# Two-layer attention trunk with pooling, top-k sparse attention and windowed sink attention

A Trainium2 kernel in Tile, and a series of changes to it. Each change is traced through the code, then its result is given.

The kernel runs 512 tokens of width 2048 through two layers: the first mixes causal pooling with top-k sparse attention, the second uses windowed attention with sinks. Weight units are loaded by DMA into the "wr" ring, split by ScalarE and VectorE into high and low float32r parts in "wh" and "wl", and multiplied in three terms, so that TensorE sums them in PSUM. Projections are generators in `queue`; `pump` advances them one K-tile at a time, `tick` fires callbacks set with `later`, and `attend` interleaves these steps with the logits of one head pair and the values of the pair before. Eight PSUM banks are shared as four tags of two ("acc", "S", "T", "O"), and `lay0`, `mix`, `att0` and `lay1` are scoped pools beside the permanent `cst` and `sb`. The written order of each engine's instructions, the generated semaphores and the release of slots after the last reader order all accesses.

## The inputs

The reference program's inputs, by name, type and shape:

~~~text
x: float32 [1, 512, 2048]
rel_bias: float32 [32, 32]
even_norm: float32 [1, 2048]
even_w_in: float32 [1, 2048, 5328]
even_pool_w: float32 [1, 4, 256, 256]
even_pool_scale: float32 [1, 1024]
even_q_gain: float32 [1, 64]
even_k_gain: float32 [1, 64]
even_w_out: float32 [1, 2048, 2048]
odd_norm: float32 [1, 2048]
odd_w_in: float32 [1, 2048, 4608]
odd_q_gain: float32 [1, 64]
odd_k_gain: float32 [1, 64]
odd_sinks: float32 [1, 32]
odd_w_out: float32 [1, 2048, 2048]
~~~

## The kernel

This version passes the check below.

~~~python
import math
from contextlib import ExitStack
import numpy as np
import concourse.bass as bass
import concourse.tile as tile
from concourse import mybir
from concourse.masks import make_identity
from concourse._compat import with_exitstack
F32 = mybir.dt.float32
F32R = mybir.dt.float32r
BF16 = mybir.dt.bfloat16
AF = mybir.ActivationFunctionType
OP = mybir.AluOpType
AX = mybir.AxisListType
P = 128
T = 512
D = 2048
NK = D // P
NT = T // P
EPS = 1e-6
NEG = -1e30
TAKEN = -3e38
TOPK = 128
POOL_W = (2, 4, 8, 16)
E_IN = 5328
O_IN = 4608
P_IN, P_GATE, DQ, DK, D_GATE, IQ, IK = 0, 1024, 2048, 3072, 3200, 4224, 5248
OQ, OK, OG = 0, 2048, 2560
@with_exitstack
def trunk(ctx, tc, x, rel_bias, even_norm, even_w_in, even_pool_w, even_pool_scale, even_q_gain,
          even_k_gain, even_w_out, odd_norm, odd_w_in, odd_q_gain, odd_k_gain, odd_sinks,
          odd_w_out, onehot0, onehot1, out):
    nc = tc.nc
    V, S, G, PE = nc.vector, nc.scalar, nc.gpsimd, nc.tensor
    cst = ctx.enter_context(tc.tile_pool(name="cst", bufs=1))
    sb = ctx.enter_context(tc.tile_pool(name="sb", bufs=2))
    ps = ctx.enter_context(tc.tile_pool(name="ps", bufs=1, space=bass.MemoryType.PSUM))
    dr = ctx.enter_context(tc.tile_pool(name="dr", bufs=1, space=bass.MemoryType.DRAM))
    ctx.enter_context(tc.manual_schedule())
    def bank(tag):
        return ps.tile([P, 512], F32, tag=tag, name=f"ps_{tag}", bufs=2)
    def s2k():
        return sb.tile([P, 512], F32, tag="s2", name="s2", bufs=4)
    def pt():
        return sb.tile([P, 512], F32R, tag="pt", name="pt", bufs=4)
    def ap(a, off, pat):
        return bass.AP(tensor=a.tensor, offset=a.offset + off, ap=pat)
    def rd(t):
        return t.bitcast(F32)
    x2 = x.rearrange("b t d -> (b t) d")
    o2 = out.rearrange("b t d -> (b t) d")
    w_in0 = even_w_in.rearrange("l k c -> (l k) c")
    w_in1 = odd_w_in.rearrange("l k c -> (l k) c")
    w_out0 = even_w_out.rearrange("l k c -> (l k) c")
    w_out1 = odd_w_out.rearrange("l k c -> (l k) c")
    RAW = 3
    loads, raws, parts = [], {}, {}
    done = {"load": 0, "split": 0}
    def plan(view, pieces=1):
        loads.append((view, pieces))
        return len(loads) - 1
    def load_to(n):
        while done["load"] < min(n, len(loads)):
            i = done["load"]
            raw = sb.tile([P, 1024], F32, tag="wr", name="wr", bufs=RAW)
            for view, src in loads[i][0]:
                if src is None:
                    G.memset(view(raw), 0.0)
                else:
                    nc.sync.dma_start(out=view(raw), in_=src)
            raws[i] = raw
            done["load"] += 1
    def split_to(n):
        while done["split"] < min(n, len(loads)):
            i = done["split"]
            load_to(i + 1)
            raw = raws.pop(i)
            hi = sb.tile([P, 1024], F32R, tag="wh", name="wh", bufs=3)
            lo = sb.tile([P, 1024], F32R, tag="wl", name="wl", bufs=3)
            w = 1024 // loads[i][1]
            for c in range(0, 1024, w):
                S.copy(hi[:, c:c + w], raw[:, c:c + w])
                V.tensor_tensor(out=lo[:, c:c + w], in0=raw[:, c:c + w], in1=rd(hi[:, c:c + w]),
                                op=OP.subtract)
            parts[i] = (hi, lo)
            done["split"] += 1
            load_to(i + 1 + RAW)
    def plan_cols(w, ncols, c0, k0):
        return plan([(lambda r: r.rearrange("p (k c) -> p k c", k=8),
                      ap(w, k0 * P * ncols + c0, [[ncols, P], [P * ncols, 8], [1, P]]))])
    def plan_rows(w, ncols, c0, k0):
        return plan([(lambda r: r.rearrange("p (k c) -> p k c", k=2),
                      ap(w, k0 * P * ncols + c0, [[ncols, P], [P * ncols, 2], [1, 512]]))])
    def view(n, k):
        split_to(n + 1)
        return [t.rearrange("p (k c) -> p k c", k=k) for t in parts[n]]
    def mm3(o, wh, wl, xh, xl, start, stop):
        PE.matmul(o, wh, xh, start=start, stop=False)
        PE.matmul(o, wh, xl, start=False, stop=False)
        PE.matmul(o, wl, xh, start=False, stop=stop)
    queue, deferred = [], []
    count = {"queued": 0, "done": 0}
    def col_job(acts, w, ncols, c0, finish, hook=None):
        us = [plan_cols(w, ncols, c0, k0) for k0 in (0, 8)]
        def run():
            acc = bank("acc")
            for k in range(NK):
                hi, lo = view(us[k // 8], 8)
                a = acts[k]
                mm3(acc, hi[:, k % 8, :], lo[:, k % 8, :], a[:, 0, :], a[:, 1, :], k == 0, k == NK - 1)
                if k % 8 == 1:
                    split_to(us[k // 8] + 2)
                if hook:
                    hook(k)
                if k == NK - 1:
                    finish(acc)
                yield
        queue.append(run())
        count["queued"] += NK
    def row_job(acts, w, ncols, c0, banks, finish):
        us = [plan_rows(w, ncols, c0, k0) for k0 in range(0, NK, 2)]
        def run():
            acc = [bank(t) for t in banks]
            for k in range(NK):
                u = view(us[k // 2], 2)
                a = acts[k]
                for i in range(NT):
                    for n, (xx, ww) in enumerate(((0, 0), (1, 0), (0, 1))):
                        PE.matmul(acc[i], a[:, xx, i * P:(i + 1) * P], u[ww][:, k % 2, :],
                                  start=(k == 0 and n == 0), stop=(k == NK - 1 and n == 2))
                if k % 2 == 0:
                    split_to(us[k // 2] + 2)
                if k == NK - 1:
                    finish(acc)
                yield
        queue.append(run())
        count["queued"] += NK
    def tick():
        for d in deferred:
            d[0] -= 1
        while deferred and deferred[0][0] <= 0:
            deferred.pop(0)[1]()
    def pump(n):
        while n > 0 and queue:
            if next(queue[0], "end") == "end":
                queue.pop(0)
                continue
            n -= 1
            count["done"] += 1
            tick()
    def drain():
        while queue:
            pump(1)
        while deferred:
            deferred.pop(0)[1]()
    def later(n, f):
        deferred.append([n, f])
        deferred.sort(key=lambda d: d[0])
    xs = {}
    for c in range(4):
        for i in range(NT):
            xs[i, c] = sb.tile([P, 512], F32, tag="y", name="xs", bufs=16)
    def load_x(c):
        for i in range(NT):
            nc.sync.dma_start(out=xs[i, c], in_=x2[i * P:(i + 1) * P, c * 512:(c + 1) * 512])
    def small_unit(k0):
        v4 = lambda r: r.rearrange("p (k c) -> p k c", k=4)
        return plan([
            (lambda r: v4(r)[:, :, 208:256], None),
            (lambda r: v4(r)[:, :, 0:128], ap(w_in0, k0 * P * E_IN + DK, [[E_IN, P], [P * E_IN, 4], [1, 128]])),
            (lambda r: v4(r)[:, :, 128:208], ap(w_in0, k0 * P * E_IN + IK, [[E_IN, P], [P * E_IN, 4], [1, 80]])),
        ], 4)
    small_us, iq_us = {}, {}
    small_us[0] = small_unit(0)
    iq_us[0, 0] = plan_cols(w_in0, E_IN, IQ, 0)
    small_us[1] = small_unit(4)
    small_us[2] = small_unit(8)
    iq_us[0, 1] = plan_cols(w_in0, E_IN, IQ, 8)
    small_us[3] = small_unit(12)
    load_x(0)
    load_to(2)
    load_x(1)
    load_to(3)
    ident = cst.tile([P, P], F32, name="ident")
    make_identity(nc, ident)
    gain0 = cst.tile([P, NK], F32, name="gain0")
    gain1 = cst.tile([P, NK], F32, name="gain1")
    pscale = cst.tile([P, 8], F32, name="pscale")
    qg0 = cst.tile([P, 1], F32, name="qg0")
    qg1 = cst.tile([P, 1], F32, name="qg1")
    kg0 = cst.tile([P, 64], F32, name="kg0")
    kg1 = cst.tile([P, 64], F32, name="kg1")
    sinks = cst.tile([P, 32], F32, name="sinks")
    relb = cst.tile([33, 32], F32, name="relb")
    nc.scalar.dma_start(out=gain0, in_=ap(even_norm, 0, [[1, P], [P, NK]]))
    def load_constants():
        nc.sync.dma_start(out=gain1, in_=ap(odd_norm, 0, [[1, P], [P, NK]]))
        nc.sync.dma_start(out=pscale, in_=ap(even_pool_scale, 0, [[1, P], [P, 8]]))
        for h in range(2):
            nc.sync.dma_start(out=qg0[h * 64:(h + 1) * 64], in_=ap(even_q_gain, 0, [[1, 64], [1, 1]]))
            nc.sync.dma_start(out=qg1[h * 64:(h + 1) * 64], in_=ap(odd_q_gain, 0, [[1, 64], [1, 1]]))
        nc.sync.dma_start(out=kg0, in_=ap(even_k_gain, 0, [[0, P], [1, 64]]))
        nc.sync.dma_start(out=kg1, in_=ap(odd_k_gain, 0, [[0, P], [1, 64]]))
        nc.sync.dma_start(out=sinks, in_=ap(odd_sinks, 0, [[0, P], [1, 32]]))
        nc.sync.dma_start(out=relb[0:32, :], in_=rel_bias)
        V.tensor_scalar(out=pscale, in0=pscale, scalar1=2.0, scalar2=None, op0=OP.mult)
    mhalf = cst.tile([P, 32], F32, name="mhalf")
    G.memset(mhalf, -0.5)
    halves = cst.tile([P, 2], F32, name="halves")
    G.memset(halves, 0.0)
    G.memset(halves[0:64, 0:1], 1.0)
    G.memset(halves[64:128, 1:2], 1.0)
    ones1 = cst.tile([P, 1], F32, name="ones1")
    G.memset(ones1, 1.0)
    G.memset(relb, 1.0)
    cinv = cst.tile([P, 4, 16], F32, name="cinv")
    cnt = cst.tile([P, 16], F32, name="cnt")
    G.iota(cnt, pattern=[[1, 16]], base=1, channel_multiplier=0, allow_small_or_imprecise_dtypes=True)
    for g, w in enumerate(POOL_W):
        V.tensor_scalar(out=cinv[:, g, :], in0=cnt, scalar1=float(w), scalar2=None, op0=OP.min)
    V.reciprocal(out=cinv, in_=cinv)
    def rsqrt(v, n, name):
        r = cst.tile([P, n], F32, name=name + "r", tag="rs_r", bufs=2)
        u = cst.tile([P, n], F32, name=name + "u", tag="rs_u", bufs=2)
        G.tensor_tensor(out=r, in0=v, in1=mhalf[:, :n], op=OP.pow)
        G.tensor_tensor(out=u, in0=r, in1=v, op=OP.mult)
        G.tensor_tensor(out=u, in0=u, in1=r, op=OP.mult)
        G.tensor_scalar(out=u, in0=u, scalar1=-0.5, scalar2=1.5, op0=OP.mult, op1=OP.add)
        o = cst.tile([P, n], F32, name=name, tag="rs_o", bufs=4)
        G.tensor_tensor(out=o, in0=r, in1=u, op=OP.mult)
        return o
    def head_scale(ss, rstd, rstd2, shape, extra, name):
        n = shape[0] * shape[1]
        v = cst.tile([P, n], F32, name=name + "v", tag="rs_v", bufs=2)
        v3 = v.rearrange("p (a b) -> p a b", a=shape[0])
        V.tensor_tensor(out=v3, in0=ss, in1=rstd2[:, :, None].to_broadcast([P, shape[0], shape[1]]),
                        op=OP.mult)
        G.tensor_scalar(out=v, in0=v, scalar1=1.0 / 64, scalar2=EPS, op0=OP.mult, op1=OP.add)
        r = rsqrt(v, n, name)
        o = cst.tile([P, n], F32, name=name + "o", tag="hs_o", bufs=4)
        o3 = o.rearrange("p (a b) -> p a b", a=shape[0])
        G.tensor_tensor(out=o3, in0=r.rearrange("p (a b) -> p a b", a=shape[0]),
                        in1=rstd[:, :, None].to_broadcast([P, shape[0], shape[1]]), op=OP.mult)
        if extra != 1.0:
            G.tensor_scalar(out=o, in0=o, scalar1=extra, scalar2=None, op0=OP.mult)
        return o3
    def token_scales(ssq, name):
        v = cst.tile([P, NT], F32, name=name + "v")
        V.tensor_scalar(out=v, in0=ssq, scalar1=1.0 / D, scalar2=EPS, op0=OP.mult, op1=OP.add)
        r = rsqrt(v, NT, name)
        rstd = cst.tile([P, NT], F32, name=name + "rstd")
        rstd2 = cst.tile([P, NT], F32, name=name + "rstd2")
        rh = cst.tile([P, NT], F32, name=name + "rh")
        G.tensor_copy(out=rstd, in_=r)
        G.tensor_tensor(out=rstd2, in0=rstd, in1=rstd, op=OP.mult)
        G.tensor_scalar(out=rh, in0=rstd, scalar1=0.5, scalar2=None, op0=OP.mult)
        R = cst.tile([P, 512], F32, tag="R", name=name + "R", bufs=1)
        def spread(tag):
            b = bank(tag)
            for i in range(NT):
                PE.matmul(b[:, i * P:(i + 1) * P], rh[:, i:i + 1].to_broadcast([P, P]), ident,
                          start=True, stop=True)
            S.copy(R, b)
        return rstd, rstd2, R, spread
    def stack(src, t0, n, scale=None):
        q = sb.tile([P, 2, 512], F32R, tag="qS", name="qS", bufs=3)
        for h in range(2):
            a, o = slice(h * 64, h * 64 + 64), slice(64 - h * 64, 128 - h * 64)
            if scale is None:
                S.copy(q[a, h, :n], src[a, t0:t0 + n])
                V.tensor_tensor(out=q[o, h, :n], in0=src[a, t0:t0 + n], in1=rd(q[a, h, :n]), op=OP.subtract)
            else:
                S.activation(q[a, h, :n], src[a, t0:t0 + n], AF.Copy, scale=scale[a, 0:1])
                V.scalar_tensor_tensor(out=q[o, h, :n], in0=src[a, t0:t0 + n], scalar=scale[a, 0:1],
                                       in1=rd(q[a, h, :n]), op0=OP.mult, op1=OP.subtract)
        return q
    def silu(src, R):
        u = s2k()
        V.tensor_tensor(out=u, in0=src, in1=R, op=OP.mult)
        t = sb.tile([P, 512], F32, tag="gt", name="gt", bufs=2)
        S.activation(t, u, AF.Tanh)
        V.scalar_tensor_tensor(out=t, in0=t, scalar=1.0, in1=u, op0=OP.add, op1=OP.mult)
        return t
    y = {}
    def y_tile(k):
        y[k] = sb.tile([P, 512], F32, tag="y", name="y", bufs=16)
        return y[k]
    def split_tile(src, name):
        a = sb.tile([P, 2, 512], F32R, tag="h", name=name, bufs=16)
        S.copy(a[:, 0, :], src)
        V.tensor_tensor(out=a[:, 1, :], in0=src, in1=rd(a[:, 0, :]), op=OP.subtract)
        return a
    class Pair:
        def __init__(self, pool, nb, off, units, width, fill, products, vals, sink=None, yk=0):
            self.pool, self.off, self.units, self.width = pool, off, units, width
            self.fill, self.products, self.vals, self.sink, self.yk = fill, products, vals, sink, yk
            self.L, self.ob, self.pend = [], {}, None
        def start(self):
            for h in range(2):
                l = self.pool.tile([P, self.off[-1]], F32, tag="L", name="L", bufs=4)
                self.L.append(l)
            self.fill(self.L)
        def logits(self, h, q, rq, grow):
            l = self.L[h]
            nmx = cst.tile([P, NT], F32, tag="nmx", name="nmx", bufs=2)
            ss = cst.tile([P, NT], F32, tag="ss", name="ss", bufs=2)
            rs = cst.tile([P, NT], F32, tag="rs", name="rs", bufs=2)
            for step in self.products:
                s = bank("S")
                for b, dst, n, k0, kn, kt in step:
                    for part in range(2):
                        PE.matmul(s[:, dst:dst + kn], q[:, h, b * P:(b + 1) * P], kt()[:, part, k0:k0 + kn],
                                  start=part == 0, stop=part == 1)
                for b, dst, n, k0, kn, kt in step:
                    lb = l[:, self.off[b]:self.off[b + 1]]
                    V.scalar_tensor_tensor(out=lb, in0=s[:, dst:dst + n], scalar=rq[:, b, h:h + 1],
                                           in1=grow(h, b, lb), op0=OP.mult, op1=OP.add)
                b0, b1 = step[0][0], step[-1][0] + 1
                m = nmx[:, b0:b1]
                if b1 - b0 == 1:
                    V.reduce_max(out=m, in_=l[:, self.off[b0]:self.off[b1]], axis=AX.X, negate=self.sink is None)
                else:
                    V.reduce_max(out=m, in_=l[:, self.off[b0]:self.off[b1]].rearrange("p (b n) -> p b n", b=b1 - b0),
                                 axis=AX.X, negate=self.sink is None)
                if self.sink is not None:
                    V.tensor_scalar(out=m, in0=m, scalar1=self.sink(h), scalar2=-1.0, op0=OP.max, op1=OP.mult)
                for b in range(b0, b1):
                    lb = l[:, self.off[b]:self.off[b + 1]]
                    S.activation(lb, lb, AF.Exp, bias=nmx[:, b:b + 1], scale=1.0, accum_out=ss[:, b:b + 1])
                yield
            if self.sink is not None:
                es = cst.tile([P, NT], F32, tag="es", name="es", bufs=2)
                S.activation(es, nmx, AF.Exp, bias=self.sink(h), scale=1.0)
                V.tensor_tensor(out=ss, in0=ss, in1=es, op=OP.add)
            V.reciprocal(out=rs, in_=ss)
            for b in range(NT):
                lb = l[:, self.off[b]:self.off[b + 1]]
                S.activation(lb, lb, AF.Copy, scale=rs[:, b:b + 1])
        def values(self):
            self.yt = y_tile(self.yk)
            us = self.units
            for n0 in range(0, len(us) + 2, 2):
                grp = us[n0:n0 + 2]
                if grp:
                    tb = bank("T")
                    for n, u in enumerate(grp):
                        for h in range(2):
                            PE.transpose(tb[:, (2 * n + h) * P:(2 * n + h + 1) * P],
                                         self.L[h][:, u[1]:u[1] + P], ident)
                    w = 256 * len(grp)
                    hi, lo = pt(), pt()
                    S.copy(hi[:, :w], tb[:, :w])
                    V.tensor_tensor(out=lo[:, :w], in0=tb[:, :w], in1=rd(hi[:, :w]), op=OP.subtract)
                    new = (grp, hi, lo)
                else:
                    new = None
                if self.pend:
                    self.products_of(*self.pend)
                self.pend = new
                yield
        def products_of(self, grp, hi, lo):
            for n, u in enumerate(grp):
                half = u[0] // 2
                if half not in self.ob:
                    self.ob[half] = bank("O")
                o = self.ob[half][:, u[0] % 2 * 256:u[0] % 2 * 256 + 256]
                for part in range(2):
                    PE.matmul(o, self.vals(u[2]), (hi, lo)[part][:, n * 256:(n + 1) * 256],
                              start=u[3] and part == 0, stop=u[4] and part == 1)
                if u[4] and u[0] % 2 == 1:
                    self.combine(half)
        def combine(self, half):
            o4 = self.ob[half].rearrange("p (b h q) -> p b h q", b=2, h=2)
            t = sb.tile([P, 2, P], F32, tag="ot", name="ot", bufs=1)
            yv = self.yt[:, half * 256:(half + 1) * 256].rearrange("p (b q) -> p b q", b=2)
            S.copy(t[0:64], o4[64:128, :, 0, :])
            S.copy(t[64:128], o4[0:64, :, 1, :])
            V.tensor_tensor(out=yv[0:64], in0=o4[0:64, :, 0, :], in1=t[0:64], op=OP.add)
            V.tensor_tensor(out=yv[64:128], in0=o4[64:128, :, 1, :], in1=t[64:128], op=OP.add)
    def q_job(acts, w, ncols, c0, gain, qs, j, scales):
        def finish(acc):
            q = stack(acc, 0, 512, gain)
            sq = s2k()
            S.activation(sq, acc, AF.Square)
            def stats():
                b = bank("O")
                for i in range(NT):
                    PE.matmul(b[:, 2 * i:2 * i + 2], sq[:, i * P:(i + 1) * P], halves, start=True, stop=True)
                rstd, rstd2 = scales()
                qs[j] = (q, head_scale(b[:, 0:8].rearrange("p (i h) -> p i h", i=NT), rstd, rstd2,
                                       (NT, 2), 0.125, f"rq{j}"))
            later(4, stats)
        col_job(acts, w, ncols, c0, finish)
    def attend(pairs, qs, grow, pumps, before, after):
        n = len(pairs)
        for j in range(n + 1):
            before(j)
            lg = vl = iter(())
            if j < n:
                q, rq = qs[j]
                def two(j=j, q=q, rq=rq):
                    for h in range(2):
                        yield from pairs[j].logits(h, q, rq, grow)
                lg = two()
            if j:
                vl = pairs[j - 1].values()
            total = max(0, pumps(j) - count["done"])
            steps = []
            alive = [g for g in (vl, lg)]
            spent, k = 0, 0
            while alive:
                for g in list(alive):
                    if next(g, "end") == "end":
                        alive.remove(g)
                        continue
                    k += 1
                    want = total * min(k, 13) // 14
                    pump(want - spent)
                    spent = max(spent, want)
            if j + 1 < n:
                pairs[j + 1].start()
            pump(total - spent)
            after(j)
    lay0 = tc.tile_pool(name="lay0", bufs=1)
    l0 = lay0.__enter__()
    kT = l0.tile([P, 2, 512], F32R, name="kT")
    vv = l0.tile([P, NT, P], F32R, name="vv")
    MO = (0, 128, 384, 768, 1280)
    mask = l0.tile([P, 1280], BF16, name="mask")
    G.memset(mask[:, 0:128], 0.0)
    G.affine_select(out=mask[:, 0:128], in_=mask[:, 0:128], compare_op=OP.is_ge, fill=NEG, base=0,
                    pattern=[[-1, P]], channel_multiplier=1)
    mix_scope = tc.tile_pool(name="mix", bufs=1)
    mx = mix_scope.__enter__()
    ikT = mx.tile([P, 2, 512], F32R, name="ikT")
    SO = {1: 0, 2: 256, 3: 640}
    score = mx.tile([P, 1152], F32, name="score")
    G.memset(score, 0.0)
    for b in (1, 2, 3):
        d = score[:, SO[b] + b * P:SO[b] + (b + 1) * P]
        G.affine_select(out=d, in_=d, compare_op=OP.is_ge, fill=NEG, base=0, pattern=[[-1, P]],
                        channel_multiplier=1)
    xT = dr.tile([D, T], F32, name="xT")
    x1 = dr.tile([T, D], F32, name="x1")
    acts = {}
    def x_tile(k):
        b = bank("O")
        for i in range(NT):
            PE.transpose(b[:, i * P:(i + 1) * P], xs[i, k // 4][:, k % 4 * P:(k % 4 + 1) * P], ident)
        a = sb.tile([P, 2, 512], F32R, tag="h", name="h", bufs=16)
        S.activation(a[:, 0, :], b, AF.Copy, scale=gain0[:, k:k + 1])
        V.scalar_tensor_tensor(out=a[:, 1, :], in0=b, scalar=gain0[:, k:k + 1], in1=rd(a[:, 0, :]),
                               op0=OP.mult, op1=OP.subtract)
        keep = s2k()
        V.tensor_copy(out=keep, in_=b)
        nc.sync.dma_start(out=xT[k * P:(k + 1) * P, :], in_=keep)
        acts[k] = a
    small_ps = [bank("S"), bank("S"), bank("T"), bank("T")]
    iq_ps = [bank("acc")]
    ssq_p = cst.tile([P, NT, 4], F32, name="ssq_p")
    x_tile(0)
    x_tile(1)
    for k in range(NK):
        sh, sl = view(small_us[k // 4], 4)
        iv = view(iq_us[0, k // 8], 8)
        if k % 4 == 1:
            split_to(small_us[min(k // 4 + 1, 3)] + 1)
        if k == 1:
            load_x(2)
        if k == 4:
            load_x(3)
        a = acts[k]
        mm3(iq_ps[0], iv[0][:, k % 8, :], iv[1][:, k % 8, :], a[:, 0, :], a[:, 1, :], k == 0, k == NK - 1)
        if k + 2 < NK:
            x_tile(k + 2)
        for i in range(NT):
            for n, (xx, ww) in enumerate(((0, sh), (1, sh), (0, sl))):
                PE.matmul(small_ps[i][:, 0:256], a[:, xx, i * P:(i + 1) * P], ww[:, k % 4, :],
                          start=(k == 0 and n == 0), stop=(k == NK - 1 and n == 2))
        if k == 6:
            load_constants()
        if 2 <= k < 10:
            for m in (2 * (k - 2), 2 * (k - 2) + 1):
                sq = s2k()
                S.activation(sq, xs[m % 4, m // 4], AF.Square, accum_out=ssq_p[:, m % 4, m // 4:m // 4 + 1])
        if k == 10:
            ssq = cst.tile([P, NT], F32, name="ssq")
            V.reduce_sum(out=ssq, in_=ssq_p, axis=AX.X)
            rstd, rstd2, R, spread = token_scales(ssq, "n0")
    qs0 = {}
    iq_st = [stack(iq_ps[0], P, 384)]
    for j in range(1, 8):
        col_job(acts, w_in0, E_IN, IQ + j * P, lambda acc: iq_st.append(stack(acc, P, 384)))
    pw = even_pool_w.rearrange("l g c d -> (l g c) d")
    pooled = {}
    def pool_in(g, half):
        def finish(acc):
            a = mx.tile([P, 528], F32, tag="pa", name="pa", bufs=1)
            G.memset(a[:, 0:16], 0.0)
            V.tensor_tensor(out=a[:, 16:528], in0=acc, in1=R, op=OP.mult)
            prev, w = a, 1
            for n in range(g + 1):
                t = mx.tile([P, 528], F32, tag="pss", name="pss", bufs=2)
                lo = 2 * w - 1
                G.tensor_tensor(out=t[:, lo:528], in0=prev[:, lo:528], in1=prev[:, lo - w:528 - w], op=OP.add)
                prev, w = t, 2 * w
            d = s2k()
            V.scalar_tensor_tensor(out=d[:, 16:512], in0=prev[:, 32:528], scalar=1.0 / w, in1=a[:, 32:528],
                                   op0=OP.mult, op1=OP.subtract)
            G.tensor_tensor(out=d[:, 0:16], in0=prev[:, 16:32], in1=cinv[:, g, :], op=OP.mult)
            G.tensor_tensor(out=d[:, 0:16], in0=d[:, 0:16], in1=a[:, 16:32], op=OP.subtract)
            hi, lo = pt(), pt()
            S.copy(hi, d)
            V.tensor_tensor(out=lo, in0=d, in1=rd(hi), op=OP.subtract)
            pooled[g, half] = (hi, lo)
        col_job(acts, w_in0, E_IN, P_IN + (2 * g + half) * P, finish)
    pws = {}
    def pool_gate(g, m):
        def finish(acc):
            if m == 0:
                raw = s2k()
                nc.sync.dma_start(out=raw.rearrange("p (k d) -> p k d", k=2),
                                  in_=ap(pw, g * 256 * 256, [[256, P], [P * 256, 2], [1, 256]]))
                ph = mx.tile([P, 512], F32R, tag="ph", name="ph", bufs=1)
                pl = mx.tile([P, 512], F32R, tag="pl", name="pl", bufs=1)
                S.copy(ph, raw)
                V.tensor_tensor(out=pl, in0=raw, in1=rd(ph), op=OP.subtract)
                pws[g] = [t.rearrange("p (k d) -> p k d", k=2) for t in (ph, pl)]
            gt = silu(acc, R)
            def mix():
                ph, pl = pws[g]
                b = bank("O")
                for k in range(2):
                    mm3(b, ph[:, k, m * P:(m + 1) * P], pl[:, k, m * P:(m + 1) * P], *pooled[g, k],
                        k == 0, k == 1)
                V.scalar_tensor_tensor(out=y_tile(2 * g + m), in0=b, scalar=pscale[:, 2 * g + m:2 * g + m + 1],
                                       in1=gt, op0=OP.mult, op1=OP.mult)
            later(6, mix)
        col_job(acts, w_in0, E_IN, P_GATE + (2 * g + m) * P, finish)
    scales = lambda: (rstd, rstd2)
    for g in range(4):
        pool_in(g, 0)
        pool_in(g, 1)
        if g == 3:
            q_job(acts, w_in0, E_IN, DQ, qg0, qs0, 0, scales)
        pool_gate(g, 0)
        pool_gate(g, 1)
    gates = {}
    def gate_job(acts, w, ncols, c0, j, R, hook=None):
        def finish(acc):
            gates[j] = silu(acc, R)
        col_job(acts, w, ncols, c0, finish, hook)
    ya = {}
    def give(k):
        ya[k] = split_tile(y[k], "yh")
    base0 = count["queued"]
    for j in range(8):
        if j < 7:
            q_job(acts, w_in0, E_IN, DQ + (j + 1) * P, qg0, qs0, j + 1, scales)
        gate_job(acts, w_in0, E_IN, D_GATE + j * P, j, R, (lambda k: k < 14 and give(k)) if j == 7 else None)
    h1 = {}
    acts1 = {}
    sums = {}
    def out0_job(m):
        xt = []
        def hook(k):
            if k == 4:
                xt.append(s2k())
                nc.sync.dma_start(out=xt[0], in_=xT[m * P:(m + 1) * P, :])
            if m == NK - 1 and k:
                acts1[k - 1] = split_tile(h1[k - 1], "h1s")
        def finish(acc):
            t = xt[0]
            V.tensor_tensor(out=t, in0=acc, in1=t, op=OP.add)
            h1[m] = sb.tile([P, 512], F32, tag="y", name="h1", bufs=16)
            S.activation(h1[m], t, AF.Copy, scale=gain1[:, m:m + 1])
            sq = s2k()
            S.activation(sq, t, AF.Square)
            if m == 0:
                sums[0] = sb.tile([P, 2, 512], F32, tag="qS", name="ssum", bufs=3)[:, 0, :]
                G.tensor_copy(out=sums[0], in_=sq)
            else:
                G.tensor_tensor(out=sums[0], in0=sums[0], in1=sq, op=OP.add)
            def back():
                b = bank("T")
                for i in range(NT):
                    PE.transpose(b[:, i * P:(i + 1) * P], t[:, i * P:(i + 1) * P], ident)
                st = sb.tile([P, 512], F32, tag="gt", name="st", bufs=2)
                S.copy(st, b)
                nc.sync.dma_start(out=ap(x1, m * P, [[D, P], [P * D, NT], [1, P]]),
                                  in_=st.rearrange("p (i c) -> p i c", i=NT))
            later(5, back)
        col_job(ya, w_out0, D, m * P, finish, hook)
    for m in range(NK):
        out0_job(m)
    ssk = cst.tile([P, NT], F32, name="ssk")
    sq = s2k()
    for i in range(NT):
        S.activation(sq[:, i * 64:(i + 1) * 64], small_ps[i][:, 0:64], AF.Square, accum_out=ssk[:, i:i + 1])
    rk = head_scale(ssk[:, :, None], rstd, rstd2, (NT, 1), 1.0, "rk0")
    iw = cst.tile([P, NT, 16], F32, name="iw")
    rw = cst.tile([P, NT], F32, name="rw")
    G.tensor_scalar(out=rw, in0=rstd, scalar1=1.0 / 32, scalar2=None, op0=OP.mult)
    kdt = sb.tile([P, NT, 256], F32, tag="qS", name="kdt", bufs=3)
    kds = []
    for i in range(NT):
        p = small_ps[i]
        kd = kdt[:, i, :]
        kd3 = kd.rearrange("p (a r d) -> p a r d", a=2, r=2)
        kds.append(kd)
        V.tensor_scalar(out=kd3[:, 0, :, :], in0=p[:, None, 128:192].to_broadcast([P, 2, 64]),
                        scalar1=rstd[:, i:i + 1], scalar2=None, op0=OP.mult)
        S.activation(vv[:, i, 0:64], p[:, 64:128], AF.Copy, scale=rstd[:, i:i + 1])
        V.scalar_tensor_tensor(out=vv[:, i, 64:128], in0=p[:, 64:128], scalar=rstd[:, i:i + 1],
                               in1=rd(vv[:, i, 0:64]), op0=OP.mult, op1=OP.subtract)
        V.tensor_scalar(out=iw[:, i, :], in0=p[:, 192:208], scalar1=rstd[:, i:i + 1],
                        scalar2=rw[:, i:i + 1], op0=OP.mult, op1=OP.mult)
    for i in range(NT):
        p, kd3 = small_ps[i], kds[i].rearrange("p (a r d) -> p a r d", a=2, r=2)
        V.scalar_tensor_tensor(out=kd3[:, 1, 0, :], in0=p[:, 0:64], scalar=rk[:, i, 0:1], in1=kg0,
                               op0=OP.mult, op1=OP.mult)
        V.tensor_copy(out=kd3[:, 1, 1, :], in_=kd3[:, 1, 0, :])
    def key_pair():
        for n, t in ((0, ikT), (1, kT)):
            b = bank("O")
            for i in range(NT):
                PE.transpose(b[:, i * P:(i + 1) * P], kds[i][:, n * P:(n + 1) * P], ident)
            S.copy(t[:, 0, :], b)
            V.tensor_tensor(out=t[:, 1, :], in0=b, in1=rd(t[:, 0, :]), op=OP.subtract)
    pump(8)
    spread("O")
    pump(4)
    key_pair()
    def index_scores(j):
        q = iq_st[j]
        for h in range(2):
            for b in (1, 2, 3):
                n = (b + 1) * P
                s = bank("S")
                for part in range(2):
                    PE.matmul(s[:, :n], q[:, h, (b - 1) * P:b * P], ikT[:, part, :n],
                              start=part == 0, stop=part == 1)
                r = s2k()
                S.activation(r[:, :n], s[:, :n], AF.Relu)
                c = score[:, SO[b]:SO[b] + n]
                V.scalar_tensor_tensor(out=c, in0=r[:, :n], scalar=iw[:, b, 2 * j + h:2 * j + h + 1],
                                       in1=c, op0=OP.mult, op1=OP.add)
                yield
    rv0 = dr.tile([16, P, 640], F32, name="rv0")
    rv1 = dr.tile([32, P, 512], F32, name="rv1")
    def bias_rows(oh, n0, n1, h0, h1_, dst):
        n, heads = n1 - n0, h1_ - h0
        t = s2k()
        nc.sync.dma_start(out=t[0:33, :n], in_=oh[:, n0:n1])
        def rows():
            b = bank("O")
            PE.matmul(b[0:heads, :n], relb[:, h0:h1_], t[0:33, :n], start=True, stop=True)
            r = s2k()
            S.copy(r[0:heads, :n], b[0:heads, :n])
            for h in range(0, heads, 4):
                nc.sync.dma_start(out=dst[h0 + h:h0 + h + 4, :, n0:n1],
                                  in_=r[h:h + 4, None, :n].to_broadcast([4, P, n]))
        later(5, rows)
    def bias_tile(pool, rv, ncols, h, n):
        g = pool.tile([P, n], F32, tag="G", name="G", bufs=2)
        nc.sync.dma_start(out=g, in_=ap(rv, h * P * ncols + 127, [[ncols - 1, P], [1, n]]))
        return g
    pump(6)
    for j in range(8):
        while len(iq_st) <= j:
            pump(1)
        for _ in index_scores(j):
            pump(2)
    n = 0
    rows = [(onehot0, 0, 512, 0, 16, rv0), (onehot0, 512, 640, 0, 16, rv0), (onehot1, 0, 512, 0, 32, rv1)]
    for b in (1, 2, 3):
        c = score[:, SO[b]:SO[b] + (b + 1) * P]
        for _ in range(TOPK // 8):
            m8 = cst.tile([P, 8], F32, tag="m8", name="m8", bufs=2)
            V.max(out=m8, in_=c)
            V.match_replace(out=c, in_to_replace=m8, in_values=c, imm_value=TAKEN)
            pump(2)
            n += 1
            if n % 16 == 4:
                bias_rows(*rows.pop(0))
        V.tensor_scalar(out=mask[:, MO[b]:MO[b + 1]], in0=c, scalar1=-2e38, scalar2=NEG,
                        op0=OP.is_gt, op1=OP.mult)
    while len(y) < 7 or 0 not in qs0:
        pump(1)
    while len(y) < 8:
        pump(1)
    mix_scope.__exit__(None, None, None)
    att_scope = tc.tile_pool(name="att0", bufs=1)
    at = att_scope.__enter__()
    G0 = {}
    def fill0(j):
        def fill(L):
            for h in range(2):
                g = G0.pop((j, h))
                for b in range(NT):
                    n = (b + 1) * P
                    G.tensor_tensor(out=L[h][:, MO[b]:MO[b + 1]], in0=g[:, 512 - n:512],
                                    in1=mask[:, MO[b]:MO[b + 1]], op=OP.add)
        return fill
    def load_bias0(j):
        for h in range(2):
            G0[j, h] = bias_tile(at, rv0, 640, 2 * j + h, 512)
    units0 = [(b, MO[b] + c * P, c, c == 0, c == b) for b in range(NT) for c in range(b + 1)]
    prod0 = [[(b, 0, (b + 1) * P, 0, max((b + 1) * P, 256), lambda: kT)] for b in range(NT)]
    pairs = [Pair(at, NT, MO, units0, 0, fill0(j), prod0, lambda c: vv[:, c, :], yk=8 + j) for j in range(8)]
    load_bias0(0)
    pairs[0].start()
    def before0(j):
        if j + 1 < 8:
            load_bias0(j + 1)
    def after0(j):
        if j:
            G.tensor_tensor(out=y[7 + j], in0=y[7 + j], in1=gates.pop(j - 1), op=OP.mult)
            if j >= 7:
                give(7 + j)
    attend(pairs, qs0, lambda h, b, lb: lb,
           lambda j: base0 + (32 * (j + 1) if j < 7 else 240 + 14 * (j - 7)), before0, after0)
    att_scope.__exit__(None, None, None)
    lay0.__exit__(None, None, None)
    drain()
    acts1[NK - 1] = split_tile(h1[NK - 1], "h1s")
    lay1 = tc.tile_pool(name="lay1", bufs=1)
    l1 = lay1.__enter__()
    kn = l1.tile([P, NT, 4, 64], F32, name="kn")
    vv1 = l1.tile([P, NT, 4, P], F32R, name="vv1")
    sc1 = {}
    kts = {}
    def kv_done(kv):
        rstd, rstd2 = sc1["rstd"], sc1["rstd2"]
        ssk1 = cst.tile([P, NT, 4], F32, name="ssk1")
        for i in range(NT):
            sq = s2k()
            S.activation(sq[:, 0:256], kv[i][:, 0:256], AF.Square)
            V.reduce_sum(out=ssk1[:, i, :], in_=sq[:, 0:256].rearrange("p (g d) -> p g d", g=4), axis=AX.X)
        rk = head_scale(ssk1, rstd, rstd2, (NT, 4), 1.0, "rk1")
        for i in range(NT):
            src = kv[i][:, 256:512].rearrange("p (g d) -> p g d", g=4)
            S.activation(vv1[:, i, :, 0:64], src, AF.Copy, scale=rstd[:, i:i + 1])
            V.scalar_tensor_tensor(out=vv1[:, i, :, 64:128], in0=src, scalar=rstd[:, i:i + 1],
                                   in1=rd(vv1[:, i, :, 0:64]), op0=OP.mult, op1=OP.subtract)
        for g in range(4):
            for i in range(NT):
                V.scalar_tensor_tensor(out=kn[:, i, g, :], in0=kv[i][:, g * 64:(g + 1) * 64],
                                       scalar=rk[:, i, g:g + 1], in1=kg1, op0=OP.mult, op1=OP.mult)
    def key_tile(g):
        b = bank("O")
        for i in range(NT):
            PE.transpose(b[0:64, i * P:(i + 1) * P], kn[:, i, g, :], ident)
        t = l1.tile([P, 2, 512], F32R, tag="kT", name="kT1", bufs=1)
        for h in range(2):
            o = slice(h * 64, h * 64 + 64)
            S.copy(t[o, 0, :], b[0:64])
            V.tensor_tensor(out=t[o, 1, :], in0=b[0:64], in1=rd(t[0:64, 0, :]), op=OP.subtract)
        kts[g] = t
    row_job(acts1, w_in1, O_IN, OK, ("acc", "acc", "S", "S"), kv_done)
    qs1 = {}
    scales1 = lambda: (sc1["rstd"], sc1["rstd2"])
    R1 = lambda: sc1["R"]
    def gate1_job(j, hook=None):
        def finish(acc):
            gates[j] = silu(acc, sc1["R"])
        col_job(acts1, w_in1, O_IN, OG + j * P, finish, hook)
    q_job(acts1, w_in1, O_IN, OQ, qg1, qs1, 0, scales1)
    q_job(acts1, w_in1, O_IN, OQ + P, qg1, qs1, 1, scales1)
    base1 = count["queued"]
    q_job(acts1, w_in1, O_IN, OQ + 2 * P, qg1, qs1, 2, scales1)
    for j in range(16):
        if j < 13:
            q_job(acts1, w_in1, O_IN, OQ + (j + 3) * P, qg1, qs1, j + 3, scales1)
        gate1_job(j, (lambda k: k < 14 and give(k)) if j == 15 else None)
    pump(3)
    b = bank("O")
    for i in range(NT):
        PE.matmul(b[:, i:i + 1], sums[0][:, i * P:(i + 1) * P], ones1, start=True, stop=True)
    ssq1 = cst.tile([P, NT], F32, name="ssq1")
    V.tensor_copy(out=ssq1, in_=b[:, 0:NT])
    sc1["rstd"], sc1["rstd2"], sc1["R"], spread = token_scales(ssq1, "n1")
    pump(4)
    spread("O")
    pump(9)
    key_tile(0)
    G1 = {}
    def load_bias1(j):
        for h in range(2):
            G1[j, h] = bias_tile(l1, rv1, 512, 2 * j + h, 384)
    units1 = [(b, b * 256 + c * P, max(b - 1, 0) + c if b else 0, c == 0, c == 1 or b == 0)
              for b in range(NT) for c in range(1 if b == 0 else 2)]
    def prods1(g):
        return [[(b, b % 2 * 256, 256, max(b - 1, 0) * P, 256, lambda: kts[g]) for b in (b0, b0 + 1)]
                for b0 in (0, 2)]
    cur = {}
    pairs = []
    for j in range(16):
        pairs.append(Pair(l1, NT, (0, 256, 512, 768, 1024), units1, 0, lambda L: None, prods1(j // 4),
                          lambda c, j=j: vv1[:, c, j // 4, :],
                          sink=lambda h, j=j: sinks[:, 2 * j + h:2 * j + h + 1], yk=j))
    load_bias1(0)
    pairs[0].start()
    def before1(j):
        cur["j"] = j
    def after1(j):
        if j % 4 == 3 and j < 15:
            key_tile(j // 4 + 1)
        if j + 1 < 16:
            load_bias1(j + 1)
        if j:
            G.tensor_tensor(out=y[j - 1], in0=y[j - 1], in1=gates.pop(j - 1), op=OP.mult)
            if j >= 15:
                give(j - 1)
    def grow1(h, b, lb):
        g = G1[cur["j"], h]
        return g[:, 128:384] if b == 0 else g[:, 0:256]
    while 0 not in qs1 or 0 not in kts:
        pump(1)
    res = {}
    def out_job(s, banks):
        def finish(acc):
            for i in range(NT):
                r = s2k()
                nc.sync.dma_start(out=r, in_=x1[i * P:(i + 1) * P, s * 512:(s + 1) * 512])
                V.tensor_tensor(out=r, in0=acc[i], in1=r, op=OP.add)
                nc.sync.dma_start(out=o2[i * P:(i + 1) * P, s * 512:(s + 1) * 512], in_=r)
        row_job(ya, w_out1, D, s * 512, banks, finish)
    out_job(0, ("acc", "acc", "S", "S"))
    attend(pairs, qs1, grow1,
           lambda j: base1 + (32 * j + 16 if j < 14 else (456, 480, 494)[j - 14]), before1, after1)
    for s in range(1, 4):
        out_job(s, ("T", "T", "O", "O") if s % 2 else ("acc", "acc", "S", "S"))
    drain()
    lay1.__exit__(None, None, None)
_INS = ["x", "rel_bias", "even_norm", "even_w_in", "even_pool_w", "even_pool_scale", "even_q_gain",
        "even_k_gain", "even_w_out", "odd_norm", "odd_w_in", "odd_q_gain", "odd_k_gain", "odd_sinks",
        "odd_w_out"]
def _onehots():
    starts = list(range(16)) + [16, 21, 27, 35, 46, 59, 77, 99, 128, 166, 216, 280, 363, 470]
    bucket = lambda n: max(i for i, s in enumerate(starts) if s <= n)
    a = np.zeros((33, 640), np.float32)
    for c in range(640):
        a[bucket(max(511 - c, 0)), c] = 1.0
    b = np.zeros((33, 512), np.float32)
    for c in range(512):
        d = 255 - c
        if 0 <= d < 128:
            b[bucket(d), c] = 1.0
        else:
            b[32, c] = NEG
    return a, b
def kernel(**inputs):
    import concourse.bacc as bacc
    from concourse.bass_utils import run_bass_kernel_spmd
    nc = bacc.Bacc("TRN2", target_bir_lowering=False, num_devices=1)
    arrays, args = {}, []
    a, b = _onehots()
    given = [(n, np.ascontiguousarray(inputs[n])) for n in _INS] + [("onehot0", a), ("onehot1", b)]
    for name, v in given:
        arrays[f"in_{name}"] = v
        args.append(nc.dram_tensor(f"in_{name}", v.shape, mybir.dt.from_np(v.dtype), kind="ExternalInput").ap())
    args.append(nc.dram_tensor("out_0", (1, T, D), F32, kind="ExternalOutput").ap())
    with tile.TileContext(nc) as tc:
        trunk(tc, *args)
    r = run_bass_kernel_spmd(nc, [arrays], core_ids=[0])
    return r.results[0]["out_0"]
~~~

## The check

Each version is built for the chip and then run in the instruction-level simulator with its race detector on. The run must end, and the outputs must be finite and agree with the reference within bounds. A version can fail by a data race (a PSUM bank conflict among them), a semaphore race, a deadlock, NaN or inf, wrong values, a read of memory that it has not written, or a refusal by the build. The simulator fills memory that was never written with NaN and refuses most reads of bytes that still belong to an earlier tile. Tile gives a tile its slot at its first write; tiles of one tag take their slots in the order in which the code first writes them, while other ready work may be reordered; a deadlock over slots is found when the kernel is built.

## Change 1, to the kernel above

~~~diff
--- before.py
+++ after.py
@@ -53,7 +53,7 @@
     w_in1 = odd_w_in.rearrange("l k c -> (l k) c")
     w_out0 = even_w_out.rearrange("l k c -> (l k) c")
     w_out1 = odd_w_out.rearrange("l k c -> (l k) c")
-    RAW = 3
+    RAW = 4
     loads, raws, parts = [], {}, {}
     done = {"load": 0, "split": 0}
     def plan(view, pieces=1):
~~~

The change raises RAW from 3 to 4, so the "wr" ring gains a fourth 4 KiB slot per partition and load_to runs one weight unit further ahead of split_to. Two things are to be checked: whether each load_to writes a "wr" slot whose previous unit split_to has already read, and whether the sb pool still fits in SBUF beside cst and the largest of the scoped pools.

`split_to` reads unit i with `S.copy` and `V.tensor_tensor` and only then calls `load_to(i + 1 + RAW)`, which issues units up to i + 4. With `bufs=RAW` equal to 4, unit i + 4 takes the slot of unit i, whose readers stand earlier in the code. `load_to(2)` and `load_to(3)` fill only three slots at the start. The ring holds.

Per partition `sb` takes s2 8 KiB, pt 8, wh 12, wl 12, y 32, qS 12, gt 4, h 64 and ot 1, and "wr" now takes 16: 169 KiB. The Trainium skill's page "SBUF — State Buffer" gives 208 KiB as usable, which leaves 39. `cst` adds about 6 KiB (`R` 2 KiB, `ident` 512 B, the rest small vectors and rings), so about 33 KiB remain.

`lay0` with `att0` needs 8.5 + 24 = 32.5 KiB. `lay1` needs `kn` 4, `vv1` 8, "kT" 4, two "G" of 1.5 and four "L" of 4, which is 35 KiB. It has no room, so the build refuses the kernel at that pool.

Verdict: the build refuses it.

Result: the version was refused by the build.

~~~text
ValueError: Not enough space for pool "lay1" with 35 kb per partition, max_allocated=0 in MemoryType.SB. There was 32.9375 kb per partition left
  Pool allocated at kernel.py:728
  line 865, in kernel: trunk(tc, *args)
~~~

## Change 2, to the kernel above

~~~diff
--- before.py
+++ after.py
@@ -389,7 +389,7 @@
                 rstd, rstd2 = scales()
                 qs[j] = (q, head_scale(b[:, 0:8].rearrange("p (i h) -> p i h", i=NT), rstd, rstd2,
                                        (NT, 2), 0.125, f"rq{j}"))
-            later(4, stats)
+            later(8, stats)
         col_job(acts, w, ncols, c0, finish)
     def attend(pairs, qs, grow, pumps, before, after):
         n = len(pairs)
@@ -405,18 +405,16 @@
             if j:
                 vl = pairs[j - 1].values()
             total = max(0, pumps(j) - count["done"])
-            steps = []
-            alive = [g for g in (vl, lg)]
-            spent, k = 0, 0
-            while alive:
-                for g in list(alive):
-                    if next(g, "end") == "end":
-                        alive.remove(g)
-                        continue
-                    k += 1
-                    want = total * min(k, 13) // 14
-                    pump(want - spent)
-                    spent = max(spent, want)
+            nl, nv = 2 * len(pairs[0].products), len(pairs[0].units) // 2 + 2
+            steps = [(0.75 * i / nl, lg) for i in range(nl)] + [(0.15 + 0.8 * i / nv, vl) for i in range(nv)]
+            spent = 0
+            for at, g in sorted(steps, key=lambda t: t[0]):
+                pump(int(at * total) - spent)
+                spent = max(spent, int(at * total))
+                next(g, None)
+            for g in (lg, vl):
+                for _ in g:
+                    pass
             if j + 1 < n:
                 pairs[j + 1].start()
             pump(total - spent)
~~~

The change delays stats from four to eight ticks and replaces the alternating loop in attend with steps of lg and vl placed at fixed fractions of the pumped work. Two things are to be checked: whether each qs[j] is set before attend reads it while sq keeps its "s2" slot, and whether combine empties each "O" bank before a later bank("O") needs that slot.

`finish` writes `sq` on a q job's sixteenth step, and `tick` already counts that step, so `later(8, stats)` fires seven steps on. In layer 0 (`base0` 384) q job j + 1 finishes at step 400 + 32j, `stats` runs at 407 + 32j and `attend` reads at 416 + 32j. In layer 1 q job j + 3 finishes at 960 + 32j and runs `stats` at 967 + 32j, two iterations before its reader; jobs 1 and 2 run `stats` at 935 and 951, before the reads at 944 and 976. The next `s2k` comes in the next job's `finish`, 16 steps later, so `sq` keeps its slot.

`values` opens `ob[0]` in its second step. In the third, unit 2 triggers `combine(0)` before unit 3 opens `ob[1]`, so one such bank is open at a time. `stats` opens and reads its bank within one call. In a 32-step iteration `ob[1]` opens after 12 steps (layer 0) or 15 (layer 1) and `stats` runs at step 23, in the slot `combine(0)` emptied. Layer 1's one extra `stats` runs at step 7, before `ob[0]`. The closing `for _ in g` exhausts `vl`, so `combine(1)` precedes the next iteration's banks.

Verdict: it passes the check.

Result: the version passed the check.

## Change 3, to the kernel above

~~~diff
--- before.py
+++ after.py
@@ -180,7 +180,7 @@
     load_x(0)
     load_to(2)
     load_x(1)
-    load_to(3)
+    load_to(4)
     ident = cst.tile([P, P], F32, name="ident")
     make_identity(nc, ident)
     gain0 = cst.tile([P, NK], F32, name="gain0")
@@ -495,7 +495,7 @@
     pooled = {}
     def pool_in(g, half):
         def finish(acc):
-            a = mx.tile([P, 528], F32, tag="pa", name="pa", bufs=1)
+            a = mx.tile([P, 528], F32, tag="pa", name="pa", bufs=2)
             G.memset(a[:, 0:16], 0.0)
             V.tensor_tensor(out=a[:, 16:528], in0=acc, in1=R, op=OP.mult)
             prev, w = a, 1
~~~

The change issues a fourth weight load before make_identity by calling load_to(4), and gives the "pa" tile in pool_in a second buffer. Two things are to be checked: whether the mix pool with two "pa" buffers fits in SBUF beside the other open pools, and whether the fourth "wr" tile can get its slot without waiting on work that itself needs instructions queued behind that load.

A "pa" tile has 528 fp32 columns, 2112 bytes, so two take 4.125 KiB. With `ikT` 4, `score` 4.5, "pss" 4.125, "ph" 2 and "pl" 2, `mix` takes 20.75 KiB. Beside it stand `lay0` 8.5, `sb` 165 and `cst` under 7, together under 202 KiB of the 208 usable by the Trainium skill's SBUF page. The space holds.

"wr" has three slots, and units 0, 1 and 2 fill them. `load_to(4)` adds unit 3, `small_us[2]`, whose first write is `G.memset(view(raw), 0.0)`. It waits for unit 0's slot. Unit 0 is read by the `S.copy` and `V.tensor_tensor` of `split_to`, first reached in the startup loop; units 1 and 2 are read later still.

`tc.manual_schedule()`, opened here without `engines=`, keeps the instructions of VectorE and GpSimd in the order in which the code writes them. On VectorE that subtract stands behind `V.tensor_scalar(out=cinv[:, g, :], in0=cnt, ...)`, which needs `G.iota(cnt, ...)`. The iota stands behind the memset on GpSimd. So the memset waits for the slot, the slot for the subtract, the subtract for `cinv`, `cinv` for the iota, and the iota for the memset: a deadlock.

Verdict: it deadlocks.

Result: the version deadlocked.

~~~text
DeadlockException: Deadlock detected!
Tile wr_102 (needed by I-103, InstMemset from kernel.py::68) is waiting for a slot of tag 'wr' (without tag= or offset=, a tile's tag is its name) of pool 'sb' (bufs=3); all of that tag's slots are held by wr_88, wr_92, wr_98.
If the tiles on a line above must be live at the same time, raise bufs= for their tag or give some of them another tag.
  line 864, in kernel: with tile.TileContext(nc) as tc:
~~~

## Change 4, on top of change 2

~~~diff
--- before.py
+++ after.py
@@ -53,17 +53,17 @@
     w_in1 = odd_w_in.rearrange("l k c -> (l k) c")
     w_out0 = even_w_out.rearrange("l k c -> (l k) c")
     w_out1 = odd_w_out.rearrange("l k c -> (l k) c")
-    RAW = 3
+    RAW, HALVES, AHEAD = 3, 6, 4
     loads, raws, parts = [], {}, {}
     done = {"load": 0, "split": 0}
-    def plan(view, pieces=1):
-        loads.append((view, pieces))
-        return len(loads) - 1
+    def plan(views):
+        loads.append(views)
+        return 2 * len(loads) - 2
     def load_to(n):
         while done["load"] < min(n, len(loads)):
             i = done["load"]
             raw = sb.tile([P, 1024], F32, tag="wr", name="wr", bufs=RAW)
-            for view, src in loads[i][0]:
+            for view, src in loads[i]:
                 if src is None:
                     G.memset(view(raw), 0.0)
                 else:
@@ -71,20 +71,18 @@
             raws[i] = raw
             done["load"] += 1
     def split_to(n):
-        while done["split"] < min(n, len(loads)):
+        while done["split"] < min(n, 2 * len(loads)):
             i = done["split"]
-            load_to(i + 1)
-            raw = raws.pop(i)
-            hi = sb.tile([P, 1024], F32R, tag="wh", name="wh", bufs=3)
-            lo = sb.tile([P, 1024], F32R, tag="wl", name="wl", bufs=3)
-            w = 1024 // loads[i][1]
-            for c in range(0, 1024, w):
-                S.copy(hi[:, c:c + w], raw[:, c:c + w])
-                V.tensor_tensor(out=lo[:, c:c + w], in0=raw[:, c:c + w], in1=rd(hi[:, c:c + w]),
-                                op=OP.subtract)
+            load_to(i // 2 + 1)
+            raw = raws[i // 2][:, i % 2 * 512:i % 2 * 512 + 512]
+            hi = sb.tile([P, 512], F32R, tag="wh", name="wh", bufs=HALVES)
+            lo = sb.tile([P, 512], F32R, tag="wl", name="wl", bufs=HALVES)
+            S.copy(hi, raw)
+            V.tensor_tensor(out=lo, in0=raw, in1=rd(hi), op=OP.subtract)
             parts[i] = (hi, lo)
             done["split"] += 1
-            load_to(i + 1 + RAW)
+            if i % 2:
+                load_to(i // 2 + 1 + RAW)
     def plan_cols(w, ncols, c0, k0):
         return plan([(lambda r: r.rearrange("p (k c) -> p k c", k=8),
                       ap(w, k0 * P * ncols + c0, [[ncols, P], [P * ncols, 8], [1, P]]))])
@@ -105,11 +103,12 @@
         def run():
             acc = bank("acc")
             for k in range(NK):
-                hi, lo = view(us[k // 8], 8)
+                u = us[k // 8] + k % 8 // 4
+                hi, lo = view(u, 4)
                 a = acts[k]
-                mm3(acc, hi[:, k % 8, :], lo[:, k % 8, :], a[:, 0, :], a[:, 1, :], k == 0, k == NK - 1)
-                if k % 8 == 1:
-                    split_to(us[k // 8] + 2)
+                mm3(acc, hi[:, k % 4, :], lo[:, k % 4, :], a[:, 0, :], a[:, 1, :], k == 0, k == NK - 1)
+                if k % 4 == 0:
+                    split_to(u + 1 + AHEAD)
                 if hook:
                     hook(k)
                 if k == NK - 1:
@@ -117,19 +116,21 @@
                 yield
         queue.append(run())
         count["queued"] += NK
-    def row_job(acts, w, ncols, c0, banks, finish):
+    def row_job(acts, w, ncols, c0, banks, finish, hook=None):
         us = [plan_rows(w, ncols, c0, k0) for k0 in range(0, NK, 2)]
         def run():
             acc = [bank(t) for t in banks]
             for k in range(NK):
-                u = view(us[k // 2], 2)
+                n = us[k // 2] + k % 2
+                u = view(n, 1)
+                split_to(n + 1 + AHEAD)
                 a = acts[k]
                 for i in range(NT):
                     for n, (xx, ww) in enumerate(((0, 0), (1, 0), (0, 1))):
-                        PE.matmul(acc[i], a[:, xx, i * P:(i + 1) * P], u[ww][:, k % 2, :],
+                        PE.matmul(acc[i], a[:, xx, i * P:(i + 1) * P], u[ww][:, 0, :],
                                   start=(k == 0 and n == 0), stop=(k == NK - 1 and n == 2))
-                if k % 2 == 0:
-                    split_to(us[k // 2] + 2)
+                if hook:
+                    hook(k)
                 if k == NK - 1:
                     finish(acc)
                 yield
@@ -169,7 +170,7 @@
             (lambda r: v4(r)[:, :, 208:256], None),
             (lambda r: v4(r)[:, :, 0:128], ap(w_in0, k0 * P * E_IN + DK, [[E_IN, P], [P * E_IN, 4], [1, 128]])),
             (lambda r: v4(r)[:, :, 128:208], ap(w_in0, k0 * P * E_IN + IK, [[E_IN, P], [P * E_IN, 4], [1, 80]])),
-        ], 4)
+        ])
     small_us, iq_us = {}, {}
     small_us[0] = small_unit(0)
     iq_us[0, 0] = plan_cols(w_in0, E_IN, IQ, 0)
@@ -459,21 +460,21 @@
     x_tile(0)
     x_tile(1)
     for k in range(NK):
-        sh, sl = view(small_us[k // 4], 4)
-        iv = view(iq_us[0, k // 8], 8)
-        if k % 4 == 1:
-            split_to(small_us[min(k // 4 + 1, 3)] + 1)
+        sh, sl = view(small_us[k // 4] + k % 4 // 2, 2)
+        iv = view(iq_us[0, k // 8] + k % 8 // 4, 4)
+        if k % 2 == 0:
+            split_to(done["split"] + 1)
         if k == 1:
             load_x(2)
         if k == 4:
             load_x(3)
         a = acts[k]
-        mm3(iq_ps[0], iv[0][:, k % 8, :], iv[1][:, k % 8, :], a[:, 0, :], a[:, 1, :], k == 0, k == NK - 1)
+        mm3(iq_ps[0], iv[0][:, k % 4, :], iv[1][:, k % 4, :], a[:, 0, :], a[:, 1, :], k == 0, k == NK - 1)
         if k + 2 < NK:
             x_tile(k + 2)
         for i in range(NT):
             for n, (xx, ww) in enumerate(((0, sh), (1, sh), (0, sl))):
-                PE.matmul(small_ps[i][:, 0:256], a[:, xx, i * P:(i + 1) * P], ww[:, k % 4, :],
+                PE.matmul(small_ps[i][:, 0:256], a[:, xx, i * P:(i + 1) * P], ww[:, k % 2, :],
                           start=(k == 0 and n == 0), stop=(k == NK - 1 and n == 2))
         if k == 6:
             load_constants()
~~~

The change splits each weight unit into two 512-column halves, with six-slot "wh" and "wl" rings and a lookahead of AHEAD halves, and re-indexes all consumers. Two things are to be checked: whether every half's matmuls are issued before split_to writes the half six later, in startup and job loops alike, and whether each "wr" tile stays held until both its halves are split.

Startup halves are 0, 1, 4, 5, 6, 7, 10, 11 for small and 2, 3, 8, 9 for iq. Halves 0 to 5 are split by k = 4 into six slots. At k = 6 half 6 replaces half 0, last read at k = 1. At k = 8 halves 7, 8, 9 replace 1, 2, 3, last read at k = 3, 3, 7. At k = 10 and 12 halves 10 and 11 replace 4 and 5, last read at k = 5 and 7.

In jobs `split_to(u + 1 + AHEAD)` reaches half u + 4, which replaces u - 2. Halves are consumed in queue order, so u - 2 is finished even in `row_job`, where the call precedes half n's matmuls. A half holds 4 column, 2 small or 1 row K-tiles, matching `k % 4`, `k % 2` and 0.

Only `if i % 2` calls `load_to(i // 2 + 1 + RAW)`: half 2u + 1 has then been split after half 2u, and unit u + 3 replaces unit u. Unit 6, planned after the startup loop, is loaded at half 12 over unit 3, whose halves 6 and 7 are split. Each raw tile outlives both splits.

Verdict: it passes the check.

Result: the version passed the check.

## Change 5, on top of change 4

~~~diff
--- before.py
+++ after.py
@@ -592,6 +592,7 @@
         col_job(ya, w_out0, D, m * P, finish, hook)
     for m in range(NK):
         out0_job(m)
+    split_to(done["split"] + 2)
     ssk = cst.tile([P, NT], F32, name="ssk")
     sq = s2k()
     for i in range(NT):
@@ -820,11 +821,15 @@
     def out_job(s, banks):
         def finish(acc):
             for i in range(NT):
-                r = s2k()
-                nc.sync.dma_start(out=r, in_=x1[i * P:(i + 1) * P, s * 512:(s + 1) * 512])
+                r = res[i]
                 V.tensor_tensor(out=r, in0=acc[i], in1=r, op=OP.add)
                 nc.sync.dma_start(out=o2[i * P:(i + 1) * P, s * 512:(s + 1) * 512], in_=r)
-        row_job(ya, w_out1, D, s * 512, banks, finish)
+        def hook(k):
+            if k in (8, 9, 10, 11):
+                i = k - 8
+                res[i] = s2k()
+                nc.sync.dma_start(out=res[i], in_=x1[i * P:(i + 1) * P, s * 512:(s + 1) * 512])
+        row_job(ya, w_out1, D, s * 512, banks, finish, hook)
     out_job(0, ("acc", "acc", "S", "S"))
     attend(pairs, qs1, grow1,
            lambda j: base1 + (32 * j + 16 if j < 14 else (456, 480, 494)[j - 14]), before1, after1)
~~~

The change splits two more weight halves after the out0_job calls, and moves the x1 loads of out_job from finish into a hook at k 8 to 11. Two things are to be checked: whether the early split_to takes only "wh", "wl" and "wr" slots whose readers are already issued, and whether no other "s2" tile needs a slot while res[0] to res[3] wait for finish.

When the new `split_to` runs, the job calls have only appended generators and nothing has been pumped, so `done["split"]` is 12 from the startup loop. Half 12 first calls `load_to(7)`: unit 6 replaces unit 3, whose halves 6 and 7 are split. Halves 12 and 13 take the "wh" and "wl" slots of 6 and 7, last multiplied at k = 9 and k = 11. After half 13, `load_to(10)` puts units 7, 8, 9 over 4, 5, 6, and halves 8 to 13 are all split by then. Every slot taken has its readers already issued.

`out_job(0)` covers steps 1409 to 1424, since `base1` is 928 and the gates end at 1408. Its hook fills the four "s2" slots at k = 8 to 11, and `finish` reads them at k = 15. Iteration 16 has no logits; `values` writes only "y", "pt" and "ot" in SBUF, and `give` writes "h". The last `stats` ran at step 1351, and gate 15's `silu` closed step 1408. In jobs 1 to 3 only `out_job` asks for "s2", and the previous `finish` has issued the add and store of each `res[i]` before the next hook.

Verdict: it passes the check.

Result: the version passed the check.

## Change 6, on top of change 4

~~~diff
--- before.py
+++ after.py
@@ -390,7 +390,7 @@
                 rstd, rstd2 = scales()
                 qs[j] = (q, head_scale(b[:, 0:8].rearrange("p (i h) -> p i h", i=NT), rstd, rstd2,
                                        (NT, 2), 0.125, f"rq{j}"))
-            later(8, stats)
+            later(4, stats)
         col_job(acts, w, ncols, c0, finish)
     def attend(pairs, qs, grow, pumps, before, after):
         n = len(pairs)
@@ -406,16 +406,18 @@
             if j:
                 vl = pairs[j - 1].values()
             total = max(0, pumps(j) - count["done"])
-            nl, nv = 2 * len(pairs[0].products), len(pairs[0].units) // 2 + 2
-            steps = [(0.75 * i / nl, lg) for i in range(nl)] + [(0.15 + 0.8 * i / nv, vl) for i in range(nv)]
-            spent = 0
-            for at, g in sorted(steps, key=lambda t: t[0]):
-                pump(int(at * total) - spent)
-                spent = max(spent, int(at * total))
-                next(g, None)
-            for g in (lg, vl):
-                for _ in g:
-                    pass
+            steps = []
+            alive = [g for g in (vl, lg)]
+            spent, k = 0, 0
+            while alive:
+                for g in list(alive):
+                    if next(g, "end") == "end":
+                        alive.remove(g)
+                        continue
+                    k += 1
+                    want = total * min(k, 13) // 14
+                    pump(want - spent)
+                    spent = max(spent, want)
             if j + 1 < n:
                 pairs[j + 1].start()
             pump(total - spent)
@@ -592,6 +594,7 @@
         col_job(ya, w_out0, D, m * P, finish, hook)
     for m in range(NK):
         out0_job(m)
+    split_to(done["split"] + 2)
     ssk = cst.tile([P, NT], F32, name="ssk")
     sq = s2k()
     for i in range(NT):
@@ -820,11 +823,15 @@
     def out_job(s, banks):
         def finish(acc):
             for i in range(NT):
-                r = s2k()
-                nc.sync.dma_start(out=r, in_=x1[i * P:(i + 1) * P, s * 512:(s + 1) * 512])
+                r = res[i]
                 V.tensor_tensor(out=r, in0=acc[i], in1=r, op=OP.add)
                 nc.sync.dma_start(out=o2[i * P:(i + 1) * P, s * 512:(s + 1) * 512], in_=r)
-        row_job(ya, w_out1, D, s * 512, banks, finish)
+        def hook(k):
+            if k in (8, 9, 10, 11):
+                i = k - 8
+                res[i] = s2k()
+                nc.sync.dma_start(out=res[i], in_=x1[i * P:(i + 1) * P, s * 512:(s + 1) * 512])
+        row_job(ya, w_out1, D, s * 512, banks, finish, hook)
     out_job(0, ("acc", "acc", "S", "S"))
     attend(pairs, qs1, grow1,
            lambda j: base1 + (32 * j + 16 if j < 14 else (456, 480, 494)[j - 14]), before1, after1)
~~~

The change restores the four-tick stats delay and alternating attend loop, splits two halves early after out0_job, and moves out_job's x1 loads into a hook. Two things are to be checked: whether res[0] to res[3] can hold all four "s2" slots until finish with no other s2k tile due, and whether the restored pacing frees each "O" bank before the ring returns to it.

The hook asks for one "s2" tile at each of k = 8 to 11, and `finish` reads all four at k = 15. `out_job(0)` starts at step 1409, in iteration 16, which has no logits; its five `values` steps pump 5 of 14 and the closing `pump` runs the hooks. `values` and `give` use "y", "pt", "ot" and "h", gate 15's `silu` is already issued, and no `stats` is pending. Jobs 1 to 3 ask for "s2" only through their hooks, after the previous `finish`. The early `split_to` writes halves 12 and 13 over 6 and 7, read by startup k = 11.

`vl` and `lg` alternate, so `values` step i is count 2i - 1. `combine(0)` precedes the opening of `ob[1]` in step 3, after 9 of 32 steps are pumped. In layer 0 `stats` runs at step 19, between `values` steps 5 and 6, in the slot `combine(0)` emptied. In layer 1 `combine(1)` comes after 18 steps, before that `stats`; iteration 1's extra one runs at step 3, before `ob[0]` opens. The loop exhausts `vl`, so every "O" bank is emptied before its slot is needed.

Verdict: it passes the check.

Result: the version passed the check.
